# A change to a kernel

A Trainium2 kernel in raw Bass. Each change is traced through the code before it is run; then its result is given, and at the end why.

## The inputs

From the reference program:

~~~python
D_MODEL = 1024
BATCH = 1
SEQ = 256
DEPTH = 1
GRID_W = 64
CTX_LEN = 256
D_MIX = D_MODEL
D_FOURIER = D_MIX // 4
FOURIER_GROUPS = 4
D_FG = D_FOURIER // FOURIER_GROUPS
HEAD_DIM = 64
NA_HEADS = (D_MIX // 2) // HEAD_DIM
D_NA = NA_HEADS * HEAD_DIM
D_CONV = D_MIX - D_FOURIER - D_NA
CONV_WIDTH = 3
D_IN_PROJ = D_FOURIER + 3 * D_NA + 3 * D_CONV
NA_KH = 8
NA_KW = 16
NA_QB = 16
NA_KB = 32
N_GROUPS = 4
EXPERTS_PER_GROUP = 8
N_EXPERTS = N_GROUPS * EXPERTS_PER_GROUP
TOP_K = 2
D_EXPERT = 512
EPS = 1e-6
NEG_INF = -1e30
DEPTH_2 = 4
N_HEADS = D_MODEL // HEAD_DIM
SWA_KV_HEADS = max(1, N_HEADS // 8)
N_MIXERS = 3
SB_BLOCK = 128
MOBA_BLOCK = 256
MOBA_TOPK = 3
MOBA_QCHUNK = 16
SWA_WINDOW = 128
ROPE_THETA = 10000.0
D_FF = -(-8 * D_MODEL // (3 * 256)) * 256
_drawn_inputs = setup_inputs
def setup_inputs(seed=0):
    out = dict(first_inputs(seed))
    for name, value in second_inputs(seed + 1).items():
        if name != "x":
            out[name + "_2"] = value
    return out
def setup_inputs(seed=0):
    import zlib
    import numpy as np
    out = dict(_drawn_inputs(seed))
    spreads = {}
    factors = {'norm2': 2.68,
     'rpb': 8.0,
     'b_rg': 8.0,
     'b_re': 5.396,
     'norm_gain_2': 4.065,
     'moba_qk_gain_2': 8.0,
     'swa_qk_gain_2': 8.0,
     'swa_sinks_2': 200.0}
    for name, (base, spread) in spreads.items():
        noise = np.random.default_rng([zlib.crc32(name.encode()), seed]).standard_normal(out[name].shape)
        drawn = base * np.exp(spread * noise) if base else spread * noise
        out[name] = __import__('jax').numpy.asarray(drawn.astype(out[name].dtype))
    for name, factor in factors.items():
        out[name] = (out[name] * factor).astype(out[name].dtype)
    return out
~~~

## The kernel

This version passes the check below. Parts that the changes do not touch are left out, as marked.

~~~python
from contextlib import ExitStack
import numpy as np
import concourse.bass as bass
from concourse import mybir
F32 = mybir.dt.float32
F32R = mybir.dt.float32r
ALU = mybir.AluOpType
ACT = mybir.ActivationFunctionType
AX = mybir.AxisListType
P = 128
D = 1024
KT = D // P
T = 256
TT = T // P
HD = 64
# ... lines 16 to 21 left out
PAIRS = D // (2 * HD)
# ... lines 23 to 29 left out
MODS = 6 * KT
RING = 3
SLOT = 4096
# ... lines 33 to 36 left out
KINDS = ("sb", "moba", "swa", "sb")
# ... lines 38 to 62 left out
FIRST = {}
_at = 0
for _name, _n, _ in PHASES:
    FIRST[_name] = _at
    _at += _n
def build(nc, ins, out, subs=2 + 2 * LAYERS):
# ... lines 69 to 71 left out
    with ctx:
        offset = {}
        def sb(name, shape):
# ... lines 75 to 78 left out
        def sem(name):
            return ctx.enter_context(nc.semaphore(name))
        const = sb("const_sb", [P, N_CONST])
        vec = sb("vec_sb", [P, N_VEC])
        ring = [sb(f"ring{s}", [P, SLOT]) for s in range(RING)]
        ada_ring = [sb(f"ada_ring{s}", [P, SLOT]) for s in range(3)]
        ada_rows = sb("ada_rows", [P, N_HEAD, T])
        xT = sb("xT", [P, KT, T])
        xsq = sb("xsq", [P, KT, T])
        xn = sb("xn", [P, KT, T])
        hT = sb("hT", [P, KT, T])
        rinv = sb("rinv", [P, T])
        mixT = sb("mixT", [P, KT, T])
        work = sb("work", [P, 3, 4 * 2 * T])
        gact = [sb(f"gact{s}", [P, 2, T]) for s in range(RING)]
        mod = sb("mod", [P, MODS])
        modc = sb("modc", [P, 2 * KT])
        gain = sb("gain", [P, 3, KT])
        c_wide = sb("c_wide", [P, KT, 32])
        c2_wide = sb("c2_wide", [P, KT, 32])
        qk = sb("qk", [P, 2 * T])
        qn = sb("qn", [P, 2 * T])
        qr = sb("qr", [P, 2 * T])
        vv = sb("vv", [P, 4, P])
        stat = sb("stat", [P, 8, 4])
        wf = sb("wf", [P, 2, T])
        wr = sb("wr", [P, KT, G + E])
        logit = sb("logit", [P, TT, G + E])
        small = sb("small", [P, 16, TT])
        comb = sb("comb", [P, TT, E])
        combT = sb("combT", [E, T])
        comb_e = sb("comb_e", [E, T])
        most = sb("most", [P, 1])
        win = ctx.enter_context(nc.sbuf_tensor("win", [P, 1], mybir.dt.int32))
        bank = [ctx.enter_context(nc.psum_tensor(f"bank{i}", [P, 512], F32)) for i in range(8)]
# ... lines 114 to 124 left out
        def split_views(ring, xsq, xn, hT, mixT, work, qk, qn, qr, vv):
            v = {"xsq": xsq, "hT": hT}
            v["whi"] = [(mixT if f < 2 else xn)[:, 4 * (f % 2):4 * (f % 2) + 4, :].rearrange("p a (b n) -> p (a b) n", n=P) for f in range(4)]
            v["whd"] = [b[:, 0:P * (hi - lo)] for b, lo, hi in zip(
                (flat(mixT)[:, 0:4 * T], flat(mixT)[:, 4 * T:], flat(vv), flat(work)[:, FT * T:]), parts, parts[1:])]
            v["hid_hi"] = [b[:, :].rearrange("p (t n) -> p t n", t=2) for b in (qk, qn, qr)] + [
# ... lines 131 to 136 stand in the diff
        part = split_views([as_parts(f"ring{s}", [P, SLOT]) for s in range(RING)],
                           *(as_parts(n, [P, KT, T]) for n in ("xsq", "xn", "hT", "mixT")), as_parts("work", [P, 3, 4 * 2 * T]),
                           *(as_parts(n, [P, 2 * T]) for n in ("qk", "qn", "qr")), as_parts("vv", [P, 4, P]))
        hid = full["hid"]
        mix_hi = nc.alloc_sbuf_tensor_at("mix_hi", [P, KT, T], F32R, offset=offset["work"] + 4 * 4096)
        mix_lo = nc.alloc_sbuf_tensor_at("mix_lo", [P, KT, T], F32R, offset=offset["mixT"])
# ... lines 143 to 148 stand in the diff
        pick = flat(mixT)[:, 0:TT * PACK * CAP].rearrange("p (t n) -> p t n", t=TT)
        spread = flat(mixT)[:, T:2 * T].rearrange("p (t n) -> p t n", t=TT)
        spreadT = flat(mixT)[:, 2 * T:3 * T]
        ye = flat(mixT)[:, 3 * T:4 * T]
# ... lines 153 to 165 left out
        landed = [sem(f"landed{s}") for s in range(RING)]
        used = [sem(f"used{s}") for s in range(RING)]
        loaded, const_loaded, rest_loaded, ctx_loaded, x_loaded, bias_loaded, side_loaded, head_loaded, head_used = (
            sem(n) for n in ("loaded", "const_loaded", "rest_loaded", "ctx_loaded", "x_loaded", "bias_loaded", "side_loaded", "head_loaded", "head_used"))
        ada_landed = [sem(f"ada_landed{s}") for s in range(3)]
        ada_used, ada_taken, mods_taken = sem("ada_used"), sem("ada_taken"), sem("mods_taken")
        rows_ready, ada_cols = sem("rows_ready"), sem("ada_cols")
        silu_done, mods_done, mods_step, mods_ready = (sem(n) for n in ("silu_done", "mods_done", "mods_step", "mods_ready"))
        sq_ready, ssq_done, ln_ms, rinv_ready, xn_ready, h_ready = (
            sem(n) for n in ("sq_ready", "ssq_done", "ln_ms", "rinv_ready", "xn_ready", "h_ready"))
        y_done, x_done = sem("y_done"), sem("x_done")
        bias_masked = sem("bias_masked")
        mix_proj, mix_act, mix_dve, dft_pe, dft_act = (sem(n) for n in ("mix_proj", "mix_act", "mix_dve", "dft_pe", "dft_act"))
        na = {n: sem("na_" + n) for n in (
            "qk_proj", "qk_ready", "v_ready", "scores", "s_ready", "mx", "m_ready", "e_ready", "rs", "p_ready",
            "t_done", "pt_act", "pt_dve", "o_done", "o_ready", "ada_row", "ada_done", "ada_ready")}
        sk = {n: sem("sb_" + n) for n in (
            "qk_proj", "qk_ready", "v_ready", "scores", "zm_ready", "abs", "exp", "ln", "sp_ready", "suffix",
            "w_ready", "a_ready", "o_done", "o_ready")}
        sf = {n: sem("sf_" + n) for n in (
            "qk_proj", "raw", "ssum", "ln", "rinv", "qn_ready", "rope", "rot", "qr_ready", "v_ready", "scores",
            "s_ready", "mx", "m_ready", "sink_in", "e_ready", "rs", "p_ready", "t_done", "pt_act", "pt_dve",
            "o_done", "o_ready")}
        sw = {n: sem("sw_" + n) for n in ("k_proj", "squared", "sin_ready", "k_ready")}
        route_done, route_act, route_step, hot_ready, top_ready, sel_ready, ranked, win_ready = (
            sem(n) for n in ("route_done", "route_act", "route_step", "hot_ready", "top_ready", "sel_ready", "ranked", "win_ready"))
        tok_turned, tok_act, tok_dve, zeroed, y_sum = (sem(n) for n in ("tok_turned", "tok_act", "tok_dve", "zeroed", "y_sum"))
        comb_turned, comb_ready, comb_sel, comb_bc, moe_gu, moe_silu, moe_mul, moe_hid = (
            sem(n) for n in ("comb_turned", "comb_ready", "comb_sel", "comb_bc", "moe_gu", "moe_silu", "moe_mul", "moe_hid"))
# ... lines 195 to 201 stand in the diff
        stored = sem("stored")
        block = ctx.enter_context(nc.Block())
        def slot(n):
            return ring[n % RING]
        def split_count(i, step, down=False):
            return (GU + KT) * i + (GU if down else 0) + step
        def wait_chunk(eng, n, r=0):
            eng.wait_ge(landed[n % RING], 16 * (n // RING + 1) + 16 * r)
        def wait_used(eng, n, r=0):
            eng.wait_ge(used[n % RING], n // RING + 1 + r)
# ... lines 212 to 223 left out
        def moe_branches(eng, expert, packed, before=None):
# ... lines 225 to 240 left out
        def group(j):
            return j * 2 // PAIRS
        GROUP = 3
        GROUPS = {"attn": ((6, 0), (6, T), (7, 0), (7, T)), "pairs": ((0, 0), (0, T), (2, 0), (2, T)),
                  "ffn": ((6, 0), (6, T), (7, 0), (7, T)), "down": ((4, 0), (4, T), (0, 0), (0, T)),
                  "norm2": ((1, 0), (1, T), (2, 0), (2, T)), "final": ((0, 0), (0, T), (1, 0), (1, T))}
        def group_bank(place, c):
            b, at = GROUPS[place][c]
            return bank[b][:, at:at + T] if c < GROUP else bank[b][:, at:at + 4 * GROUP]
        def ada_slot(m):
# ... lines 251 to 256 stand in the diff
        @block.sync
        def _(sp):
            sp.dma_start(vec[:, :], ins["vec"]).then_inc(loaded, 16)
            const_first, const_rest = const[:, 0:N_FIRST], const[:, N_FIRST:]
            between = [((const_first, ins["const"][:, 0:N_FIRST], const_loaded), (xT[:, :, :], ins["xT"], x_loaded)),
# ... lines 262 to 265 left out
            for name, count, width in phases:
                n0 = FIRST[name]
# ... lines 268 to 284 left out
            sp.dma_start(out, xT[:, :, :]).then_inc(stored, 16)
            sp.wait_ge(stored, 16)
        @block.gpsimd
        def _(pool):
# ... lines 289 to 292 left out
            for m in range(12 * LAYERS):
                if m == 0:
                    pool.wait_ge(head_used, 1)
                if m == 1:
                    wait_used(pool, FIRST["out_0"] - RING)
# ... lines 298 to 303 left out
        def _(pe):
            mm = nc.tensor.matmul
            def norm(e):
                b = norm_bank(e)
                for k in range(KT):
                    pe.wait_ge(sq_ready, KT * e + k + 1)
                    m = mm(b[:, 0:T], cst("ones"), xsq[:, k, :], start=k == 0, stop=k == KT - 1)
                m.then_inc(ssq_done, 1)
            def project(dst, w, lo, h, ready=None):
                for k in range(KT):
                    if ready is not None:
                        pe.wait_ge(h_ready, ready + k + 1)
                    m = mm(dst, w[:, k, lo:lo + P], h[:, k, :], start=k == 0, stop=k == KT - 1)
                return m
            def rows(dst, w, lo, n, h, t0=0, t1=TT):
                for t in range(t0, t1):
                    for k in range(KT):
                        m = mm(dst[:, t, :], h[:, k, t * P:(t + 1) * P], w[:, k, lo:lo + n], start=k == 0, stop=k == KT - 1)
                return m
            def split_product(dst, w, x, start, stop):
                for a, b in ((0, 0), (0, 1), (1, 0)):
                    m = mm(dst, w[a], x[b], start=start and (a, b) == (0, 0), stop=stop and a == 1)
                return m
            def chunk3(n, cols):
                return slot(n)[:, 0:KT * cols].rearrange("p (k n) -> p k n", k=KT)
            def out_proj(i):
                g = 4 * i + 3
                for c in range(2):
                    n = FIRST[f"out_{i + 1}"] + c
                    if c == 1:
                        group_columns(g, "pairs")
# ... lines 335 to 341 stand in the diff
                            m = split_product(bank[(4 + 4 * c + f) % 8][:, 0:T], (w_out_hi[f][:, k, :], part["w_gu"](n, f)[:, k, :]),
                                              (mix_hi[:, k, :], mix_lo[:, k, :]), k == 0, k == KT - 1)
                        m.then_inc(y_done if f < 3 else used[n % RING], 1)
            MIX_TILES = ((0, 0), (0, T), (2, 0), (2, T), (1, 0), (1, T), (6, 0), (7, 0))
            MIX_ORDER = (0, 1, 6, 7, 2, 3, 4, 5)
            def mix_out(d, k0, k1):
                n = FIRST["out_0"] + d // 4
# ... lines 349 to 351 left out
                for k in MIX_ORDER[k0:k1]:
                    m = mm(bank[b][:, at:at + T], chunk3(n, 512)[:, k, d % 4 * P:(d % 4 + 1) * P], mixT[:, k, :],
# ... lines 354 to 370 left out
            def ada(n, dst, r=0):
                wait_chunk(pe, n, r)
                four_tiles(dst, c_wide, chunk3(n, 512)).then_inc(used[n % RING], 1)
# ... lines 374 to 391 left out
            norm(0)
            ada(2, bank[6][:, 0:T])
            pe.wait_ge(ln_ms, 1)
            norm(1)
# ... lines 396 to 404 left out
            rows(bank[0][:, :].rearrange("p (t n) -> p t n", t=TT), chunk3(n, 512), 0, T, hT).then_inc(mix_proj, 1)
            project(bank[1][:, 0:T], chunk3(n, 512), 256, hT)
            project(bank[1][:, T:2 * T], chunk3(n, 512), 384, hT).then_inc(used[n % RING], 1)
# ... lines 408 to 411 left out
            project(bank[2][:, T:2 * T], chunk3(n, 512), 128, hT).then_inc(mix_proj, 1)
            pe.wait_ge(rinv_ready, 2)
            project(bank[3][:, 0:T], chunk3(n, 512), 256, hT)
            project(bank[3][:, T:2 * T], chunk3(n, 512), 384, hT).then_inc(used[n % RING], 1)
# ... lines 416 to 437 left out
            def na_pair(j, first, last):
                s = slot(n0)
                r = j
                if not last:
# ... lines 442 to 447 left out
                    project(bank[2][:, 0:T], w, P, hcT).then_inc(na["qk_proj"], 1)
# ... lines 449 to 452 left out
                    rows(v4[:, 2:4, :], w, 2 * P, P, hcT).then_inc(used[n0 % RING], 1)
# ... lines 454 to 496 left out
            for d in range(6):
                m = mix_out(d, KT - 1, KT)
                if d % 2:
                    m.then_inc(used[FIRST["out_0"] % RING] if d == 3 else y_done, 1)
            for d in range(6, KT):
                mix_out(d, 0, KT).then_inc(used[(FIRST["out_0"] + 1) % RING] if d == 7 else y_done, 1)
            if subs > 1:
# ... lines 504 to 506 left out
                rows(bank[0][:, 0:TT * (G + E)].rearrange("p (t n) -> p t n", t=TT), wr, 0, G + E, hT).then_inc(route_done, 1)
# ... lines 508 to 544 left out
                def gate_up_half(e, h, c):
# ... lines 546 to 551 left out
                    m.then_inc(used[(n0 + c) % RING], 1)
                def pack(p, first=False, last=False):
                    for h in range(PACK):
# ... lines 555 to 576 left out
                        m.then_inc(used[(n0 + 2) % RING], 1)
# ... lines 578 to 582 left out
                def expert(e):
# ... lines 584 to 587 left out
                    for f in range(FT_E):
                        if f == 3:
                            pe.wait_ge(moe_hid, 4 * e + 1)
                        for half in range(2):
                            for k in range(KT):
                                at = f * T + half * P
                                m = mm(bank[f % 3][:, half * T:(half + 1) * T], half_gu(k // 4)[:, k % 4, at:at + P], hT[:, k, :],
                                       start=k == 0, stop=k == KT - 1)
                                if (f, half, k) == (FT_E - 1, 1, 3):
                                    m.then_inc(used[n0 % RING], 1)
                        m.then_inc(moe_gu if f < FT_E - 1 else used[(n0 + 1) % RING], 1)
# ... lines 599 to 605 left out
                    m.then_inc(used[(n0 + 2) % RING], 1)
# ... lines 607 to 612 left out
                group_rows(1, "final")
                norm(3)
                group_columns(1, "final")
            for i in layers:
                norm(4 + 2 * i)
                pe.wait_ge(mods_taken, 4 * i + 2)
                group_rows(4 * i + 2, "attn")
                x0 = KT * (4 + i)
                n0 = FIRST.get(f"pair_{i}")
                base = epoch(i)
                def sb_pair(step, r, first=False, last=False):
# ... lines 624 to 633 stand in the diff
                        pe.wait_ge(sk["sp_ready"], j)
                        for h in range(2):
                            sp_ = soft_l[:, 2 + h, :]
                            mm(bank[6 + h][:, 0:T], cst("suffix"), sp_[:, 0:T], start=True, stop=False, skip_group_check=True)
                            mm(bank[6 + h][:, P:T], cst("ones"), sp_[:, T:TRI], start=False, stop=True, skip_group_check=True)
                            m = mm(bank[6 + h][:, T:TRI], cst("suffix"), sp_[:, T:TRI], start=True, stop=True, skip_group_check=True)
# ... lines 640 to 646 stand in the diff
                        for h in range(2):
                            m = values(bank[3], h, range(TT), tri, probT_l)
                        m.then_inc(sk["o_done"], 1)
                    if not last:
                        pe.wait_ge(sk["qk_ready"], j + 1)
# ... lines 652 to 655 left out
                        m.then_inc(sk["scores"], 1)
                def sf_pair(step, r, first=False, last=False):
                    j = step + RING * r + base
                    n = n0 + step
                    if not last:
                        wait_chunk(pe, n, r)
                        w = chunk3(n, 3 * P)
                        project(bank[0][:, 0:T], w, 0, hT, x0 if first else None)
# ... lines 664 to 672 left out
                    if not last:
                        project(bank[0][:, T:2 * T], w, P, hT).then_inc(sf["qk_proj"], 1)
                        pe.wait_ge(sf["v_ready"], j)
                        v2 = bank[1][:, 0:T].rearrange("p (t n) -> p t n", t=TT)
                        rows(v2, w, 2 * P, P, hT, 0, 1)
                        pe.wait_ge(sf["raw"], 2 * j + 2)
                        mm(bank[2][:, :], cst("headones"), xsq[:, 0:2, :], start=True, stop=True).then_inc(sf["ssum"], 1)
                        rows(v2, w, 2 * P, P, hT, 1, 2).then_inc(used[n % RING], 1)
# ... lines 681 to 696 left out
                def swa_keys():
                    n = FIRST["kv"]
                    wait_chunk(pe, n)
                    w = chunk3(n, 3 * P)
                    project(bank[0][:, 0:T], w, 0, hT, x0)
                    project(bank[0][:, T:2 * T], w, P, hT).then_inc(sw["k_proj"], 1)
                    rows(bank[1][:, 0:T].rearrange("p (t n) -> p t n", t=TT), w, 2 * P, P, hT).then_inc(used[n % RING], 1)
                    pe.wait_ge(sw["squared"], 1)
                    mm(bank[2][:, :], cst("headones"), xsq[:, 0:2, :], start=True, stop=True).then_inc(sf["ssum"], 1)
                def swa_query(j, k0, k1):
# ... lines 707 to 712 left out
                    if k1 == KT:
                        m.then_inc(used[n % RING] if j % 4 == 3 else sf["qk_proj"], 1)
                def swa_square_sum(j):
                    pe.wait_ge(sw["squared"], j + 2)
                    mm(bank[2][:, 0:T], cst("headones"), xsq[:, 0, :], start=True, stop=True).then_inc(sf["ssum"], 1)
# ... lines 718 to 744 left out
                def swa():
# ... lines 746 to 755 left out
                    for j in range(1, PAIRS + 2):
                        if j < PAIRS:
                            swa_query(j, 0, KT // 2)
                        if j <= PAIRS:
                            swa_rotate(j - 1)
                        if j < PAIRS:
                            swa_query(j, KT // 2, KT)
                        if j <= PAIRS:
                            swa_scores(j - 1)
                        if j == PAIRS + 1:
# ... lines 766 to 768 left out
                        if j < PAIRS:
# ... lines 770 to 772 left out
                if KINDS[i] == "swa":
                    swa()
                    pe.wait_ge(o_low, PAIRS * (i + 1) - 1)
                else:
                    pair = sb_pair if KINDS[i] == "sb" else sf_pair
# ... lines 778 to 780 left out
                    steps(pe, 1, PAIRS, pair)
                    pair(PAIRS, 0, last=True)
                    pe.wait_ge(o_low, PAIRS * (i + 1) - 1)
# ... lines 784 to 786 left out
                norm(5 + 2 * i)
                if i + 1 in layers:
                    group_rows(4 * i + 4, "ffn")
                n0 = FIRST[f"gu_{i}"]
                def gate_up(step, r):
                    n = n0 + step
                    s = step % RING
                    if step >= RING:
                        pe.wait_ge(ffn_hid, GU * i + step - (RING - 1) + RING * r)
                    for f in range(4):
# ... lines 797 to 803 stand in the diff
                        m.then_inc(tile_done if f < 3 else used[n % RING], 1)
                for step in range(RING):
                    gate_up(step, 0)
                    if step == 0 and i + 1 in layers:
                        group_columns(4 * i + 4, "ffn")
# ... lines 809 to 813 left out
                n1 = FIRST[f"down_{i}"]
                def down(step, r):
# ... lines 816 to 819 left out
                    for f in range(4):
                        pe.wait_ge(w_lo, 4 * split_count(i, step, True) + f + 1 + 4 * RING * r)
                        for k in range(parts[f], parts[f + 1]):
# ... lines 823 to 825 left out
                            m = split_product(b[:, 0:T], (part["whd"][f][:, at:at + P], part["w_down"](n, f)[:, at:at + P]),
                                              (part["hid_hi"][k // 2][:, k % 2, :], part["hid"][:, k, :]), k == 0, k == FT - 1)
                        m.then_inc(tile_done if f < 3 else used[n % RING], 1)
# ... lines 829 to 834 left out
        def _(act):
            A = nc.scalar.activation
            def copy(o, i):
                return nc.scalar.copy(o, i)
# ... lines 839 to 842 left out
            def norm(e, src, ready, out_t, g, shift, between=None, high=None):
                for k in range(KT):
                    if ready:
                        act.wait_ge(ready[0], ready[1] + (k + 1) * ready[2])
                    A(xsq[:, k, :], src[:, k, :], ACT.Square).then_inc(sq_ready, 1)
                if between:
                    between()
                act.wait_ge(ssq_done, e + 1)
                A(lnms, norm_bank(e)[:, 0:T], ACT.Ln, scale=1.0 / D, bias=cst("eps")).then_inc(ln_ms, 1)
                act.wait_ge(ln_ms, e + 1)
                A(rinv[:, :], lnms, ACT.Exp, scale=-0.5).then_inc(rinv_ready, 1)
                for k in range(KT):
                    act.wait_ge(xn_ready, KT * e + k + 1)
                    if high is not None:
                        A(part["xsq"][:, k, :], xn[:, k, :], ACT.Identity, bias=shift(k)).then_inc(h_hi, 1)
                    else:
                        A(out_t[:, k, :], xn[:, k, :], ACT.Identity, scale=g(k), bias=shift(k)).then_inc(h_ready, 1)
# ... lines 860 to 869 left out
            def gcol(i):
                return lambda k: gain[:, i, k:k + 1]
            def scol(t, lo):
                return lambda k: t[:, lo + k:lo + k + 1]
            for e, src, src_loaded in ((0, xT, x_loaded), (1, ctxT, ctx_loaded)):
# ... lines 875 to 879 left out
                for k in range(KT):
                    A(xsq[:, k, :], src[:, k, :], ACT.Square).then_inc(sq_ready, 1)
# ... lines 882 to 891 left out
            copy(qr[:, :], bank[0][:, :]).then_inc(dft_act, 1)
            act.wait_ge(mix_proj, 2)
            copy(gact[0][:, :, :], bank[2][:, :].rearrange("p (t n) -> p t n", t=2)).then_inc(mix_act, 1)
            act.wait_ge(dft_pe, 1)
            copy(soft[:, 0, :], bank[4][:, :])
            copy(soft[:, 1, :], bank[5][:, :]).then_inc(dft_act, 1)
            act.wait_ge(dft_pe, 2)
            copy(prob[:, 0, 0:T], bank[6][:, 0:T])
            copy(prob[:, 1, 0:T], bank[7][:, 0:T]).then_inc(dft_act, 1)
            act.wait_ge(dft_pe, 3)
            copy(mixT[:, 0, :], bank[4][:, 0:T])
            copy(mixT[:, 1, :], bank[5][:, 0:T]).then_inc(dft_act, 1)
            def na_pair(j, first, last):
# ... lines 905 to 909 left out
                if not last:
                    act.wait_ge(na["qk_proj"], j + 1)
                    copy(qk[:, :], bank[0][:, :])
                    copy(qn[:, 0:T], bank[2][:, 0:T]).then_inc(na["qk_ready"], 1)
                if not first:
                    act.wait_ge(na["t_done"], j)
                    for q in range(2):
                        m = copy(probT[:, 0, :].rearrange("p (k q n) -> p k q n", k=4, q=2)[:, :, q, :],
# ... lines 918 to 920 left out
                    copy(mixT[:, 1 + j, :], bank[3][:, 0:T]).then_inc(na["o_ready"], 1)
# ... lines 922 to 925 left out
            if subs > 1:
                act.wait_ge(mods_ready, 2)
                norm(2, xT, (x_done, 0, 1), hT, gcol(2), scol(mod, 3 * KT))
# ... lines 929 to 934 left out
                for b in range(2):
                    m = copy(htok[:, 0, b * 512:(b + 1) * 512], bank[4 + b][:, :])
                m.then_inc(tok_act, 1)
                n0 = FIRST["moe"]
                def pack(p, first=False, last=False):
                    for h in range(PACK):
# ... lines 941 to 944 left out
                        copy(spreadT, bank[3][:, 0:T]).then_inc(spread_taken, 1)
                        wait_used(act, n0 + 2, e)
                        copy(ye, bank[2][:, T:2 * T]).then_inc(y_taken, 1)
# ... lines 948 to 957 left out
                norm(3, xT, (x_done, KT, 1), xT, lambda k: vc("normf", k, 1), lambda k: cst("zero"), lambda: group_out(1, "final"))
            for i in layers:
                if i == 0:
                    ready = (h_ready, KT * 3, 1)
# ... lines 962 to 975 stand in the diff
                    if not first:
                        act.wait_ge(sk["zm_ready"], j)
                        A(lne, soft_l[:, 0:2, 0:TRI], ACT.Abs).then_inc(sk["abs"], 1)
                        act.wait_ge(sk["abs"], j)
                        A(lne, lne, ACT.Exp, scale=-1.0).then_inc(sk["exp"], 1)
                        act.wait_ge(sk["exp"], j)
# ... lines 982 to 995 stand in the diff
                        cast_out(0, 2)
                        cast_out(0, 3)
                def sf_pair(step, r, first=False, last=False):
                    j = step + RING * r + base
# ... lines 1000 to 1011 left out
                    if not last:
                        act.wait_ge(sf["qk_proj"], j + 1)
                        b2 = bank[0][:, :].rearrange("p (t n) -> p t n", t=2)
                        copy(qk[:, :], bank[0][:, :]).then_inc(sf["raw"], 1)
                        A(xsq[:, 0:2, :], b2, ACT.Square).then_inc(sf["raw"], 1)
# ... lines 1017 to 1021 left out
                    if not first:
                        act.wait_ge(sf["t_done"], j)
                        copy(probT_l[:, 0, 0:TRI], bank[6][:, 0:TRI]).then_inc(sf["pt_act"], 1)
# ... lines 1025 to 1027 left out
                        copy(mix_hi[:, j - 1 - base, :], bank[3][:, 0:T]).then_inc(sf["o_ready"], 1)
# ... lines 1029 to 1036 left out
                def swa_raw(j):
                    if j % 4 == 3:
                        wait_used(act, FIRST["qs"] + j // 4)
                    else:
                        act.wait_ge(sf["qk_proj"], base + j - j // 4 + 1)
                    copy(qk[:, j % 2 * T:(j % 2 + 1) * T], bank[j % 2][:, 0:T])
                    A(xsq[:, 0, :], bank[j % 2][:, 0:T], ACT.Square).then_inc(sw["squared"], 1)
# ... lines 1044 to 1051 left out
                def swa():
                    act.wait_ge(sw["k_proj"], 1)
                    copy(k_raw, bank[0][:, :])
                    A(xsq[:, 0:2, :], pair_of(bank[0]), ACT.Square).then_inc(sw["squared"], 1)
# ... lines 1056 to 1058 left out
                    for j in range(1, PAIRS + 2):
# ... lines 1060 to 1063 left out
                        if j >= 2:
                            act.wait_ge(sf["t_done"], base + j - 1)
                            copy(probT_l[:, 0, 0:TRI], bank[6][:, 0:TRI]).then_inc(sf["pt_act"], 1)
                        if j == PAIRS + 1:
                            cast_out(0, 1)
                        if j < PAIRS:
                            swa_inverse(j + 2, bank[2][:, 0:T], xn[:, 0, :], xn[:, 2, :])
                        if j >= 2:
                            act.wait_ge(sf["o_done"], base + j - 1)
                            copy(mix_hi[:, j - 2, :], bank[3][:, 0:T]).then_inc(sf["o_ready"], 1)
                        if j <= PAIRS:
# ... lines 1075 to 1077 left out
                if KINDS[i] == "swa":
                    swa()
                else:
                    pair = sb_pair if KINDS[i] == "sb" else sf_pair
                    pair(0, 0, first=True)
                    steps(act, 1, PAIRS, pair)
                    pair(PAIRS, 0, last=True)
                group_out(4 * i + 3, "pairs")
                for f in range(4):
                    if f < 3:
                        act.wait_ge(y_done, 3 + 6 * i + f + 1)
                    else:
                        wait_used(act, FIRST[f"out_{i + 1}"])
# ... lines 1091 to 1094 left out
                n0 = FIRST[f"gu_{i}"]
                n1 = FIRST[f"down_{i}"]
                def split(step, r, f, down=False):
# ... lines 1098 to 1102 left out
                    copy((part["whd"] if down else part["whi"])[f], (full["w_down"] if down else full["w_gu"])(n, f)).then_inc(w_hi, 1)
# ... lines 1104 to 1112 left out
                        split(step, r, f)
                def first_split():
                    wait_chunk(act, n0)
                    for f in range(2):
# ... lines 1117 to 1123 stand in the diff
                silu_tables()
                for step in range(1, RING):
                    gate_up(step, 0)
                steps(act, RING, GU, gate_up)
                def hidden(p):
                    act.wait_ge(ffn_hid, GU * i + p + 1)
                    copy(part["hid_hi"][p], hid[:, 2 * p:2 * p + 2, :]).then_inc(f_hi, 1)
# ... lines 1131 to 1152 left out
        def _(dve):
            V = nc.vector
            count = {}
            def then(ins, s):
                count[s] = count.get(s, 0) + 1
# ... lines 1158 to 1160 left out
            def normalise(e):
                dve.wait_ge(rinv_ready, e + 1)
                for k in range(KT):
                    V.tensor_tensor(xn[:, k, :], xT[:, k, :], rinv[:, :], ALU.mult).then_inc(xn_ready, 1)
            def normalise_split(e, before, g, shift):
                def scaled(k):
                    V.scalar_tensor_tensor(xn[:, k, :], xT[:, k, :], gain[:, g, k:k + 1], rinv[:, :], ALU.mult, ALU.mult).then_inc(xn_ready, 1)
                dve.wait_ge(rinv_ready, e + 1)
                for k in range(3):
                    scaled(k)
                for k in range(KT):
                    dve.wait_ge(h_hi, before + k + 1)
                    V.scalar_tensor_tensor(part["hT"][:, k, :], xn[:, k, :], mod[:, shift + k:shift + k + 1], part["xsq"][:, k, :].bitcast(F32),
                                           ALU.add, ALU.subtract).then_inc(h_lo, 1)
                    if k + 3 < KT:
                        scaled(k + 3)
# ... lines 1177 to 1220 left out
            def na_pair(j, first, last):
# ... lines 1222 to 1242 left out
                if not last:
                    wait_used(dve, FIRST["na"] + 1, j)
                    V.tensor_copy(ada_rows[:, 0, :], bank[2][:, 0:T])
                    wait_used(dve, FIRST["na"] + 2, j)
# ... lines 1247 to 1249 left out
                    wait_used(dve, FIRST["na"], j)
# ... lines 1251 to 1260 left out
            V.scalar_tensor_tensor(gain[:, 2, :], mod[:, 4 * KT:5 * KT], 1.0, vc("norm2"), ALU.add, ALU.mult).then_inc(mods_ready, 1)
            for d, (b, at) in enumerate(((0, 0), (0, T), (2, 0), (2, T), (1, 0), (1, T), (6, 0), (7, 0))):
                if d == 2 or d == 7:
                    wait_used(dve, FIRST["out_0"] + d // 4)
# ... lines 1265 to 1280 left out
            if subs > 1:
# ... lines 1282 to 1299 left out
                V.tensor_tensor(R(0, G), lg, B(S(0), G), ALU.subtract).then_inc(hot_ready, 1)
# ... lines 1301 to 1308 left out
                V.tensor_tensor(S(7), S(6), S(4), ALU.subtract).then_inc(top_ready, 1)
# ... lines 1310 to 1333 left out
                n0 = FIRST["moe"]
# ... lines 1335 to 1364 left out
                def expert(e):
                    V.tensor_scalar(comb_e[:, :], combT[:, :], const[0:E, bass.ds(CONST["ident"][0] + e, 1)], None,
                                    ALU.mult).then_inc(comb_sel, 1)
                    for f in range(FT_E):
# ... lines 1369 to 1371 left out
                        if f == 0:
                            dve.wait_ge(comb_bc, e + 1)
                            wait_used(dve, FIRST["moe"] + 2 - RING, e)
                        V.tensor_tensor(hid[:, f, :], gact[f % 3][:, 1, :], bank[3][:, 0:T], ALU.mult).then_inc(moe_hid, 1)
                moe_branches(dve, expert, packed, take_comb)
                wait_used(dve, FIRST["moe"] + 3 * E - 1)
                for d in range(KT):
                    V.scalar_tensor_tensor(xT[:, d, :], bank[4 + d // 2][:, (d % 2) * T:(d % 2 + 1) * T],
                                           mod[:, 5 * KT + d:5 * KT + d + 1], xT[:, d, :], ALU.mult, ALU.add).then_inc(x_done, 1)
# ... lines 1381 to 1394 stand in the diff
                def values(k, step, r, j, first):
                    if not first:
# ... lines 1397 to 1402 stand in the diff
                    if not first:
                        dve.wait_ge(sk["scores"], j)
# ... lines 1405 to 1410 stand in the diff
                        if last:
                            low_out(0, 0)
                        dve.wait_ge(sk["suffix"], j)
                        for h in range(2):
                            m = V.tensor_tensor(prob_l[:, 2 + h, 0:TRI], soft_l[:, h, 0:TRI], bank[6 + h][:, 0:TRI], ALU.subtract)
# ... lines 1416 to 1421 stand in the diff
                        low_mix(sk, j, j - 1 - base)
                    if last:
                        low_out(0, 2)
                        low_out(0, 3)
                def sf_pair(step, r, first=False, last=False):
                    j = step + RING * r + base
                    kind = KINDS[i]
                    mask = cst("mask_" + kind)
                    if not first:
# ... lines 1431 to 1439 left out
                        snk = vec[:, bass.ds(VEC["sinks"][0] + 4 * PAIRS * (kind == "moba") + sink, 4)]
# ... lines 1441 to 1443 left out
                        V.tensor_tensor(stat[:, 4, :], snk, stat[:, 0, :], ALU.subtract).then_inc(sf["sink_in"], 1)
# ... lines 1445 to 1493 left out
                def swa_maxima(j):
# ... lines 1495 to 1505 left out
                    V.tensor_tensor(stat[:, 4, :], vc("sinks", 4 * j, 4), stat[:, 0, :], ALU.subtract).then_inc(sf["sink_in"], 1)
# ... lines 1507 to 1516 left out
                def swa():
# ... lines 1518 to 1525 left out
                    wait_used(dve, FIRST["kv"])
# ... lines 1527 to 1536 left out
                    for j in range(1, PAIRS + 2):
                        if j <= PAIRS:
# ... lines 1539 to 1542 left out
                        if j == PAIRS + 1:
# ... lines 1544 to 1547 left out
                        if j < PAIRS:
                            swa_normed(j)
                        if j <= PAIRS:
                            swa_scale(j - 1)
                    low_out(0, 1)
                    low_mix(sf, base + PAIRS, PAIRS - 1)
                    low_out(0, 2)
                    low_out(0, 3)
                if KINDS[i] == "swa":
                    swa()
                else:
                    pair = sb_pair if KINDS[i] == "sb" else sf_pair
                    pair(0, 0, first=True)
                    take_mods(4 * i + 2, "attn")
                    steps(dve, 1, PAIRS, pair)
                    pair(PAIRS, 0, last=True)
                for c in range(2):
                    for f in range(4):
                        update(c, f, FIRST[f"out_{i + 1}"] + c, 1 + i, 2)
# ... lines 1567 to 1572 left out
                def split(step, r, f, down=False):
                    dve.wait_ge(w_hi, 4 * split_count(i, step, down) + f + 1 + 4 * RING * r)
                    n = FIRST[f"down_{i}" if down else f"gu_{i}"] + step
                    if down:
                        m = V.tensor_tensor(part["w_down"](n, f), full["w_down"](n, f), part["whd"][f].bitcast(F32), ALU.subtract)
                    else:
                        m = V.tensor_tensor(part["w_gu"](n, f), full["w_gu"](n, f), part["whi"][f].bitcast(F32), ALU.subtract)
# ... lines 1580 to 1585 left out
                def gate_up(step, r):
                    for f in range(4):
                        if f == 2:
                            product(step - 1, r)
# ... lines 1590 to 1596 stand in the diff
                    gate_up(step, 0)
                    if step == 1 and i + 1 in layers:
                        take_mods(4 * i + 4, "ffn")
                steps(dve, RING, GU, gate_up)
                def hidden(p):
                    dve.wait_ge(f_hi, GU * i + p + 1)
                    two = slice(2 * p, 2 * p + 2)
                    V.tensor_tensor(part["hid"][:, two, :], hid[:, two, :], part["hid_hi"][p].bitcast(F32), ALU.subtract).then_inc(f_lo, 1)
# ... lines 1605 to 1614 left out
                def gated(step, r):
                    wait_used(dve, FIRST[f"down_{i}"] + step, r)
                    d = step + RING * r
                    x = xT[:, bass.ds(d, 1), :]
                    V.scalar_tensor_tensor(x, bank[5 + step % RING][:, 0:T].unsqueeze(1), mod[:, bass.ds(5 * KT + d, 1)], x,
# ... lines 1620 to 1630 left out
def constants():
# ... lines 1632 to 1649 left out
    sb = [k < q, k + P < q[:, P:]]
    col["mask_sb"] = np.where(np.concatenate(sb, 1), 0.0, NEG)
    rows = [(i[:, None] + a, np.arange(n)[None, :]) for a, n in ((0, P), (P, T))]
# ... lines 1653 to 1662 left out
    norm = 1.0 / np.sqrt(T * HD)
# ... lines 1664 to 1746 left out
~~~

## The check

Each version is built for the chip and then run in the instruction-level simulator with its race detector on. The run must end, and the outputs must be finite and agree with the reference within bounds. A version can fail by a data race, a semaphore race, a deadlock, NaN or inf, wrong values, a read of memory that it has not written, or a refusal by the build. The simulator fills memory that was never written with NaN and refuses most reads of bytes that still belong to an earlier tile. The race detector takes semaphore waits and drains, with what follows from them, as order. Queue order serves between TensorE's matmuls and transposes, except in the row-tile case below; on another engine it does not order a compute instruction's write after an earlier compute instruction's read, whatever the distance. It also counts as data races, when nothing orders them, two engines on one PSUM bank and 32-partition quadrant, reads included; two matmuls from different row tiles of one tiling mode into one bank and quadrant; and two Pool instructions in which different Q7 cores both read or both write the same 16 partitions, the cores being counted from each operand's start partition. A wait on an engine's compute instruction covers its earlier compute instructions. Most reads of SBUF or PSUM bytes last written under another tensor's name are refused, padding included.

## Change 1, to the kernel above

~~~diff
--- before.py
+++ after.py
@@ -131,6 +131,7 @@
                 b[:, 2 * c:2 * c + 2, :] for b in (xn, hT) for c in range(4)]
             v["hid"] = flat(work)[:, 0:FT * T].rearrange("p (f t) -> p f t", f=FT)
             v["w_gu"] = lambda n, f: ring[n % RING][:, :].rearrange("p (k n) -> p k n", k=KT)[:, :, f * P:(f + 1) * P]
+            v["w_pair"] = lambda n, f: ring[n % RING][:, 0:3 * KT * P].rearrange("p (k n) -> p k n", k=KT)[:, :, f * P:(f + 1) * P]
             v["w_down"] = lambda n, f: ring[n % RING][:, parts[f] * P:parts[f + 1] * P]
             return v
         full = split_views(ring, xsq, xn, hT, mixT, work, qk, qn, qr, vv)
@@ -143,6 +144,7 @@
         w_out_hi = [nc.alloc_sbuf_tensor_at("w_out_hi0", [P, KT, P], F32R, offset=offset["const_sb"] + 4 * CONST["dft"][0]),
                     nc.alloc_sbuf_tensor_at("w_out_hi1", [P, KT, P], F32R, offset=offset["gact0"])]
         w_out_hi = [t[:, :, :] for t in w_out_hi] + part["whi"][2:4]
+        w_pair_hi = (w_out_hi[1], w_out_hi[0], part["whi"][2])
         htok = flat(xn).rearrange("p (t d) -> p t d", t=TT)
         pos = logit[:, :, 0:E]
         xg = flat(xsq)[:, 0:KT * PACK * CAP].rearrange("p (k n) -> p k n", k=KT)
@@ -195,7 +197,7 @@
         picked, gathered, x_packed, spread_ready, spread_turned, spread_taken, e_silu, e_hidden, e_turned, e_taken, y_taken, y_spread = (
             sem(n) for n in ("picked", "gathered", "x_packed", "spread_ready", "spread_turned", "spread_taken", "e_silu", "e_hidden",
                              "e_turned", "e_taken", "y_taken", "y_spread"))
-        out_hi, out_lo, o_low = (sem(n) for n in ("out_hi", "out_lo", "o_low"))
+        attn_hi, attn_lo, o_low = (sem(n) for n in ("attn_hi", "attn_lo", "o_low"))
         w_hi, w_lo, h_hi, h_lo, f_hi, f_lo, tile_done = (
             sem(n) for n in ("w_hi", "w_lo", "h_hi", "h_lo", "f_hi", "f_lo", "tile_done"))
         ffn_silu, ffn_hid = sem("ffn_silu"), sem("ffn_hid")
@@ -251,6 +253,12 @@
             return (2, 1, 0)[m % 3]
         def norm_bank(e):
             return bank[4 if e == 2 or e > 4 and e % 2 else 3]
+        def pair_splits(layer):
+            return 8 * layer + 3 * PAIRS * sum(KINDS[i] == "sb" for i in range(layer))
+        def out_splits(layer):
+            return pair_splits(layer) + 3 * PAIRS * (KINDS[layer] == "sb")
+        def split_norms(layer, ffn):
+            return KT * (layer + sum(KINDS[i] == "sb" for i in range(layer + ffn)))
         def epoch(layer):
             kind = KINDS[layer] == "sb"
             return PAIRS * sum((KINDS[i] == "sb") == kind for i in range(layer))
@@ -335,7 +343,7 @@
                     for f in range(4):
                         if (c, f) == (1, 2):
                             pe.wait_ge(mods_taken, g + 1)
-                        pe.wait_ge(out_lo, 8 * i + 4 * c + f + 1)
+                        pe.wait_ge(attn_lo, out_splits(i) + 4 * c + f + 1)
                         for k in range(KT):
                             if (c, f, k) == (0, 0, KT - 1):
                                 pe.wait_ge(o_low, PAIRS * (i + 1))
@@ -624,10 +632,14 @@
                     j = step + RING * r + base
                     n = n0 + step
                     if not last:
-                        wait_chunk(pe, n, r)
-                        w = chunk3(n, 3 * P)
-                        project(bank[0][:, 0:T], w, 0, hT, x0 if first else None)
-                        project(bank[0][:, T:2 * T], w, P, hT).then_inc(sk["qk_proj"], 1)
+                        for f in range(2):
+                            pe.wait_ge(attn_lo, pair_splits(i) + 3 * step + f + 1 + 3 * RING * r)
+                            for k in range(KT):
+                                if first and f == 0:
+                                    pe.wait_ge(h_lo, split_norms(i, False) + k + 1)
+                                m = split_product(bank[0][:, f * T:(f + 1) * T], (w_pair_hi[f][:, k, :], part["w_pair"](n, f)[:, k, :]),
+                                                  (part["xsq"][:, k, :], part["hT"][:, k, :]), k == 0, k == KT - 1)
+                        m.then_inc(sk["qk_proj"], 1)
                     if last:
                         group_rows(4 * i + 3, "pairs")
                     if not first:
@@ -640,7 +652,12 @@
                         m.then_inc(sk["suffix"], 1)
                     if not last:
                         pe.wait_ge(sk["v_ready"], j)
-                        rows(bank[1][:, 0:T].rearrange("p (t n) -> p t n", t=TT), w, 2 * P, P, hT).then_inc(used[n % RING], 1)
+                        pe.wait_ge(attn_lo, pair_splits(i) + 3 * step + 3 + 3 * RING * r)
+                        for t in range(TT):
+                            for k in range(KT):
+                                m = split_product(bank[1][:, t * P:(t + 1) * P], (part["xsq"][:, k, t * P:(t + 1) * P], part["hT"][:, k, t * P:(t + 1) * P]),
+                                                  (w_pair_hi[2][:, k, :], part["w_pair"](n, 2)[:, k, :]), k == 0, k == KT - 1)
+                        m.then_inc(used[n % RING], 1)
                     if not first:
                         pe.wait_ge(sk["v_ready"], j)
                         pe.wait_ge(sk["a_ready"], j)
@@ -797,7 +814,7 @@
                         pe.wait_ge(w_lo, 4 * split_count(i, step) + f + 1 + 4 * RING * r)
                         for k in range(KT):
                             if (step, f) == (0, 0):
-                                pe.wait_ge(h_lo, KT * i + k + 1)
+                                pe.wait_ge(h_lo, split_norms(i, True) + k + 1)
                             dst = bank[2 * s + f // 2][:, f % 2 * T:(f % 2 + 1) * T]
                             m = split_product(dst, (part["whi"][f][:, k, :], part["w_gu"](n, f)[:, k, :]), (part["xsq"][:, k, :], part["hT"][:, k, :]),
                                               k == 0, k == KT - 1)
@@ -962,14 +979,26 @@
                 else:
                     ready = (x_done, KT * (1 + 2 * i), 1)
                 act.wait_ge(mods_ready, 3 + 2 * i)
-                norm(4 + 2 * i, xT, ready, hT, gcol(0), scol(mod, 0))
+                n0 = FIRST.get(f"pair_{i}")
+                def cast_pair(step, r, f):
+                    if f == 0:
+                        wait_chunk(act, n0 + step, r)
+                    copy(w_pair_hi[f], full["w_pair"](n0 + step, f)).then_inc(attn_hi, 1)
+                def first_pair():
+                    for f in range(2):
+                        cast_pair(0, 0, f)
+                split_h = KINDS[i] == "sb"
+                norm(4 + 2 * i, xT, ready, hT, gcol(0), scol(mod, 0), first_pair if split_h else None, split_h or None)
+                if split_h:
+                    act.wait_ge(h_lo, split_norms(i, False) + 4)
+                    cast_pair(0, 0, 2)
                 group_out(4 * i + 2, "attn")
                 base = epoch(i)
                 def cast_out(c, f):
                     n = FIRST[f"out_{i + 1}"] + c
                     if f == 0:
                         wait_chunk(act, n)
-                    copy(w_out_hi[f], full["w_gu"](n, f)).then_inc(out_hi, 1)
+                    copy(w_out_hi[f], full["w_gu"](n, f)).then_inc(attn_hi, 1)
                 def sb_pair(step, r, first=False, last=False):
                     j = step + RING * r + base
                     lne = prob_l[:, 0:2, 0:TRI]
@@ -982,14 +1011,22 @@
                         A(lne, lne, ACT.Ln, bias=1.0).then_inc(sk["ln"], 1)
                     if last:
                         cast_out(0, 0)
+                    following = not last and step + 1 < PAIRS
                     if not last:
                         act.wait_ge(sk["qk_proj"], j + 1)
                         copy(qk[:, :], bank[0][:, :]).then_inc(sk["qk_ready"], 1)
+                    if following:
+                        cast_pair(step + 1, r, 0)
                     if not first:
                         act.wait_ge(sk["w_ready"], j)
                         A(probT_l[:, :, 0:TRI], prob_l[:, 2:4, 0:TRI], ACT.Exp).then_inc(sk["a_ready"], 1)
                         if last:
                             cast_out(0, 1)
+                    if following:
+                        cast_pair(step + 1, r, 1)
+                        wait_used(act, n0 + step, r)
+                        cast_pair(step + 1, r, 2)
+                    if not first:
                         act.wait_ge(sk["o_done"], j)
                         copy(mix_hi[:, j - 1 - base, :], bank[3][:, 0:T]).then_inc(sk["o_ready"], 1)
                     if last:
@@ -1117,7 +1154,7 @@
                         split(0, 0, f)
                 norm(5 + 2 * i, xT, (x_done, KT * (2 + 2 * i), 1), hT, gcol(2), scol(mod, 3 * KT), first_split, True)
                 for f in range(2, 4):
-                    act.wait_ge(h_lo, KT * i + 4 * (f - 1))
+                    act.wait_ge(h_lo, split_norms(i, True) + 4 * (f - 1))
                     split(0, 0, f)
                 if i + 1 in layers:
                     group_out(4 * i + 4, "ffn")
@@ -1381,14 +1418,13 @@
                 normalise(3)
                 take_mods(1, "final")
             for i in layers:
-                normalise(4 + 2 * i)
                 n0 = FIRST.get(f"pair_{i}")
                 base = epoch(i)
                 def low_out(c, f):
                     n = FIRST[f"out_{i + 1}"] + c
-                    dve.wait_ge(out_hi, 8 * i + 4 * c + f + 1)
+                    dve.wait_ge(attn_hi, out_splits(i) + 4 * c + f + 1)
                     V.tensor_tensor(part["w_gu"](n, f), full["w_gu"](n, f), w_out_hi[f][:, :, :].bitcast(F32),
-                                    ALU.subtract).then_inc(out_lo, 1)
+                                    ALU.subtract).then_inc(attn_lo, 1)
                 def low_mix(k, j, at):
                     dve.wait_ge(k["o_ready"], j)
                     V.tensor_tensor(mix_lo[:, at, :], bank[3][:, 0:T], mix_hi[:, at, :].bitcast(F32), ALU.subtract).then_inc(o_low, 1)
@@ -1397,6 +1433,17 @@
                         dve.wait_ge(k["o_done"], j)
                     wait_used(dve, n0 + step, r)
                     V.tensor_copy(vv[:, 0:2, :], bank[1][:, 0:T].rearrange("p (t n) -> p t n", t=TT)).then_inc(k["v_ready"], 1)
+                def low_pair(step, r, f):
+                    dve.wait_ge(attn_hi, pair_splits(i) + 3 * step + f + 1 + 3 * RING * r)
+                    V.tensor_tensor(part["w_pair"](n0 + step, f), full["w_pair"](n0 + step, f), w_pair_hi[f].bitcast(F32),
+                                    ALU.subtract).then_inc(attn_lo, 1)
+                if KINDS[i] == "sb":
+                    for f in range(2):
+                        low_pair(0, 0, f)
+                    normalise_split(4 + 2 * i, split_norms(i, False), 0, 0)
+                    low_pair(0, 0, 2)
+                else:
+                    normalise(4 + 2 * i)
                 def sb_pair(step, r, first=False, last=False):
                     j = step + RING * r + base
                     mask = cst("mask_sb")
@@ -1405,6 +1452,8 @@
                         for h in range(2):
                             m = V.scalar_tensor_tensor(soft_l[:, h, 0:TRI], bank[4 + h][:, 0:TRI], SCALE, mask, ALU.mult, ALU.add)
                         m.then_inc(sk["zm_ready"], 1)
+                        if not last:
+                            low_pair(step, r, 2)
                         dve.wait_ge(sk["ln"], j)
                         V.scalar_tensor_tensor(soft_l[:, 2:4, 0:TRI], soft_l[:, 0:2, 0:TRI], 0.0, prob_l[:, 0:2, 0:TRI],
                                                ALU.max, ALU.add).then_inc(sk["sp_ready"], 1)
@@ -1416,6 +1465,9 @@
                         m.then_inc(sk["w_ready"], 1)
                         if last:
                             low_out(0, 1)
+                    if not last and step + 1 < PAIRS:
+                        for f in range(2):
+                            low_pair(step + 1, r, f)
                     if not last:
                         values(sk, step, r, j, first)
                     if not first:
@@ -1590,7 +1642,7 @@
                         split(step, r, f)
                 for f in range(2):
                     split(0, 0, f)
-                normalise_split(5 + 2 * i, KT * i, 2, 3 * KT)
+                normalise_split(5 + 2 * i, split_norms(i, True), 2, 3 * KT)
                 for f in range(2, 4):
                     split(0, 0, f)
                 for step in range(1, RING):
~~~

### Trace

1. The hunks, in order.
   - Adds view `w_pair`: columns f·128 to f·128+127 of each 384-column row in a ring slot.
   - Adds `w_pair_hi`: the gact0 area, the dft constants, and `xn[:, 0:4]`.
   - Renames `out_hi`/`out_lo` to `attn_hi`/`attn_lo`.
   - Adds the count helpers `pair_splits`, `out_splits` and `split_norms`.
   - PE: the `out_proj` threshold; `sb_pair` q, k (bank 0) and v (bank 1) become split products; the gate-up `h_lo` threshold.
   - ACT: `cast_pair`, and `norm(4 + 2 * i, ...)` with `high` for "sb" layers; casts inside `sb_pair`; the feed-forward threshold.
   - DVE: `low_pair`, `normalise_split` for "sb" layers, and its feed-forward base.

2. Is the view's shape right? The old code read `chunk3(n, 3 * P)`, which is 8 rows of 384 in the first 3072 elements. `w_pair` rearranges `0:3*KT*P` = 3072 with k=8, so n=384, and f=0,1,2 select 128 columns each. `w_pair_hi[f]` is [128, 8, 128] for all three entries. Shapes match, and the slot holds 4096.

3. Do the split counters agree? KINDS is sb, moba, swa, sb.
   - `pair_splits(0)`=0 and `out_splits(0)`=24. Layer 1 starts at 8+24=32, layer 2 at 40, layer 3 at 48, with its output splits from 72.
   - DVE in layer 0 emits (0,f0), (0,f1), (0,f2), then in step 0 (1,f0), (1,f1); step 1 emits (1,f2), (2,f0), (2,f1).
   - Step 1 f=2 is the sixth increment, and PE waits for 3+3=6.
   - Step 7 emits only f=2, giving 24, and `low_out(0, 0)` makes 25, as `out_proj` expects.
   - ACT casts in the same order. The body of `steps` is left out; an absolute step with r=0 for the remainder fits these counts.

4. Can a cast overwrite an operand still in use? `cast_pair(step + 1, r, 0)` and f=1 follow ACT's wait `sk["qk_proj"], j + 1`, which the last q/k matmul raises, so PE has read both. DVE read them earlier, since PE waited on `attn_lo`. For f=2, `wait_used(act, n0 + step, r)` follows the v product. At the tail, `cast_out(0, 2)` reuses `xn[:, 0:4]` only after `o_done`, behind the last v product. Those accesses are ordered.

5. Is `xn[:, 0:4]` free when `cast_pair(0, 0, 2)` writes it? ACT waits for `h_lo` at base+4, so DVE has read tiles 0 to 3, each after ACT's own `h_hi`. `scaled(k + 3)` for k≥1 touches tile 4 and up. DVE reads `gain` and `mod` behind `rinv_ready`, which ACT raises after `mods_ready`. Closed.

6. Can a step of layer 0 cycle?
   - Start: DVE's first `low_pair` wants casts that ACT makes in `between`, after its squares and before `ssq_done`. ACT's squares need `h_ready` from its own norm(3).
   - Middle step: PE's v product needs `low_pair(step, r, 2)`, issued by DVE right after `zm_ready`, with its cast made in the previous ACT step.
   - ACT's `wait_used` comes after `a_ready`; PE's values need `a_ready` and come after `used`. DVE's following `low_pair` needs the f=1 cast, made after `w_ready`, which DVE has already raised.
   - No cycle appears in layer 0.

7. Do `h_hi` and `h_lo` counts hold? `split_norms(0, False)`=0 and `split_norms(0, True)`=8. Layer 1's feed-forward gives 8·(1+1)=16. Layer 3 gives 8·(3+1)=32 for attention and 8·(3+2)=40 for feed-forward. Eight increments per split norm, six split norms in all: consistent.

8. What becomes of `h_ready`, which the attention norm of an "sb" layer used to raise? ACT's norm has two branches: with `high is not None` each tile does `.then_inc(h_hi, 1)`, otherwise `.then_inc(h_ready, 1)`. The change passes `split_h or None`, so layers 0 and 3 now take the `h_hi` branch and raise `h_ready` not at all.

9. Who waits on `h_ready` by absolute count? PE keeps the unaltered line `x0 = KT * (4 + i)`, and `project` waits `pe.wait_ge(h_ready, ready + k + 1)`. `sf_pair` passes `x0 if first`, and `swa_keys` passes `x0`. The early count is fixed by `ready = (h_ready, KT * 3, 1)` in layer 0: norm(3) supplies values 25 to 32, so `h_ready` is 32 on entry to the layers. Feed-forward norms pass `True` for `high` and add nothing.

10. Values by hand. Before the change, layer 0 raised 33 to 40, and layer 1, with x0=8·5=40, waited for 41 to 48, which its own norm supplied. After it, layer 0 leaves 32 and layer 1's norm(6) raises 33 to 40. PE's first `h_ready` wait in the moba pair is `h_ready >= 41`, and the counter stops at 40.

11. Could anything raise it further? ACT's next `h_ready` would come from layer 2's norm. Before that ACT must run layer 1's pairs, whose `act.wait_ge(sf["qk_proj"], j + 1)` needs the PE projection that is blocked. DVE waits behind both. The line passing `first` for PE's opening pair in layer 1 is among those left out. The unconditional `x0` in `swa_keys` would fail the same way: layer 2 wants 49 and up, while its norm would bring the counter to 48 at most.

12. Remaining places: the F32R split products write 256 or 128 columns inside one bank, with `start` only on each group's first matmul. Successive groups in bank 0 or 1 finish before the next opens, so clearing the bank's written bits, as the Trainium skill's PSUM page describes, loses no partial sum. DVE's `low_pair` operands all start at partition 0, so the vector page's different-quadrant hang does not arise.

13. Weighing: the splits, reused buffers and new counters of layer 0 hold on the printed lines. The stale `x0` is met on every schedule, when PE enters layer 1: it waits for 41 from a counter that ends at 40, and ACT and DVE then wait on PE. The forecast is a hang in layer 1's first projection.

Verdict before the run: it deadlocks (chance of passing: 4 in 100).

### Result

The version deadlocked.

~~~text
DeadlockException: Deadlock detected!
simulate(): machine quiescent with 51 timeline(s) still parked — deadlock:
  core 0 I-11637: parked on SemWait { wait: SyncWait { sync_type: semaphore, id: 173, ant_name: Some("sf_qk_proj"), wait_mode: sem_ge_imm, wait_value: Some(1), wait_reg: None }, receive_overhead_ns: 8 }
  core 0 I-14026: parked on SemWait { wait: SyncWait { sync_type: semaphore, id: 177, ant_name: Some("sf_rinv"), wait_mode: sem_ge_imm, wait_value: Some(1), wait_reg: None }, receive_overhead_ns: 7 }
[cut]
~~~

## Trying a fix

Steps 8 to 11 found it. `sf_qk_proj >= 1` is ACT's wait and `sf_rinv >= 1` is likely DVE's, both behind PE's `h_ready >= 41`, whose own entry the cut text omits. The base `x0` must skip "sb" norms: 32 in layer 1, 40 in layer 2.

~~~diff
--- before.py
+++ after.py
@@ -626,5 +626,5 @@
                 pe.wait_ge(mods_taken, 4 * i + 2)
                 group_rows(4 * i + 2, "attn")
-                x0 = KT * (4 + i)
+                x0 = KT * (4 + sum(KINDS[a] != "sb" for a in range(i)))
                 n0 = FIRST.get(f"pair_{i}")
                 base = epoch(i)
~~~

Layer 1 now waits for 33 to 40 and layer 2 for 41 to 48, exactly what their norms raise; "sb" layers no longer use `x0`. Layer 0 evidently ran through, so its splits are live. The risk is a fault hidden behind the hang: layer 3 reuses `xn`, gact0 and the split counters from 48, or a left-out line waits on the old `h_ready` count. The printed counts for layer 3 agree, which favours a pass. Chance of passing: 85 in 100.

The patched version passed the check.

The run confirms the new base: the check passes with the splits in place; the patched version was not run on a chip. The patch cures the fault. It changes only where PE's counting starts, adds no wait and gives up no overlap or part of the change. No other printed place needs mending. That the `sf_rinv` wait is DVE's, and that no left-out line counts `h_ready` the old way, were guesses at left-out lines; the pass bears out the second.

## Why change 1 failed

The deciding rule is that a wait never passes when its counter cannot reach the value without work that itself lies behind that wait. Here the next increments past 40 are those of layer 2's norm, and ACT reaches them only after the projection that PE holds back. Before the change the line `x0 = KT * (4 + i)` held because every layer's attention norm raised `h_ready` eight times, layer 0's included. A chip would hang as well: the Trainium skill's page on debugging hangs lists unsatisfiable semaphore waits as a cause. On a chip this was not run.

The trace in hindsight. The forecast was right. Steps 8 to 11 decided it, and they hold. Recounted, the split counts of 24, 32, 40, 48 and 72 hold, and so do 16, 32 and 40 for `split_norms`.

Step 3 rested on the left-out body of `steps`, and step 11 on the unprinted line that passes `first` for PE's opening pair. The parked `sf_qk_proj` wait supports the latter. Since the patched version passed with only `x0` altered, the check found nothing in the doubts closed in steps 2 to 7 and 12. Step 11's second shortfall, in layer 2, is cured by the same line, though no run met it alone.

To carry over. When a change moves some layers' increments from one semaphore to another, recompute every absolute wait on the old semaphore in later layers, including layers of a kind that the change does not touch.
